# A change to a kernel

A Trainium2 kernel in raw Bass. Each change is traced through the code before it is run; then its result is given, and at the end why.

## The inputs

From the reference program:

~~~python
D_MODEL = 1024
BATCH = 1
SEQ = 256
DEPTH = 2
GRID_W = 64
CTX_LEN = 256
EPS = 1e-6
FOURIER_HEADS = 4
FOURIER_HEAD_DIM = D_MODEL // 8
FOURIER_WIDTH = FOURIER_HEADS * FOURIER_HEAD_DIM
HEAD_DIM = 64
N_Q_HEADS = (D_MODEL // 2) // HEAD_DIM
N_KV_HEADS = 2
GQA_GROUP = N_Q_HEADS // N_KV_HEADS
ATTN_WIDTH = N_Q_HEADS * HEAD_DIM
KV_WIDTH = N_KV_HEADS * HEAD_DIM
Q_END = FOURIER_WIDTH + ATTN_WIDTH
IN_WIDTH = Q_END + 2 * KV_WIDTH
MIX_WIDTH = FOURIER_WIDTH + ATTN_WIDTH
WINDOW = 128
BLOCK = 128
ROPE_THETA = 10000.0
POOL_WINDOWS = (2, 4, 8, 16)
POOL_GROUP = D_MODEL // len(POOL_WINDOWS)
FFN_HIDDEN = ((-(-8 * D_MODEL // 3)) + 255) // 256 * 256
N_EVEN = (DEPTH + 1) // 2
N_ODD = DEPTH // 2
DEPTH_2 = 1
DN_HEADS = 8
DN_HEAD_DIM = 128
DN_W = DN_HEADS * DN_HEAD_DIM
DN_CONV = 4
DN_CHUNK = 64
NSA_HEADS = 16
NSA_GROUPS = 4
NSA_REP = NSA_HEADS // NSA_GROUPS
NSA_HEAD_DIM = 64
NSA_W = NSA_HEADS * NSA_HEAD_DIM
NSA_KV_W = NSA_GROUPS * NSA_HEAD_DIM
NEG = -1e30
def setup_inputs(seed=0):
    out = dict(first_inputs(seed))
    for name, value in second_inputs(seed + 1).items():
        if name != "x":
            out[name + "_2"] = value
    return out
def setup_inputs(seed=0):
    import zlib
    import numpy as np
    out = dict(_drawn_inputs(seed))
    spreads = {}
    factors = {'ctx': 2.927,
     'norm_mix_g': 3.026,
     'attn_sink': 64.0,
     'norm_mix_2': 4.391,
     'dn_out_norm_2': 8.0,
     'nsa_q_norm_2': 8.0,
     'nsa_k_norm_cmp_2': 200.0,
     'nsa_k_norm_slc_2': 92.262,
     'nsa_k_norm_win_2': 34.4,
     'cmp_pos_k_2': 8.0,
     'cmp_pos_v_2': 29.736,
     'norm_mlp_2': 12.586}
    for name, (base, spread) in spreads.items():
        noise = np.random.default_rng([zlib.crc32(name.encode()), seed]).standard_normal(out[name].shape)
        drawn = base * np.exp(spread * noise) if base else spread * noise
        out[name] = __import__('jax').numpy.asarray(drawn.astype(out[name].dtype))
    for name, factor in factors.items():
        out[name] = (out[name] * factor).astype(out[name].dtype)
    return out
~~~

## The kernel

This version passes the check below. Parts that the changes do not touch are left out, as marked.

~~~python
from contextlib import ExitStack
import numpy as np
import concourse.bass as bass
from concourse import mybir
F32 = mybir.dt.float32
F32R = mybir.dt.float32r
ALU = mybir.AluOpType
ACT = mybir.ActivationFunctionType
AX = mybir.AxisListType.X
D = 1024
T = 256
KT = 8
EPS = 1e-6
NH0 = 22
NH2 = 32
# ... lines 16 to 40 left out
    for layer in range(2):
# ... lines 42 to 87 left out
NCON = []
# ... lines 89 to 96 left out
class Mark:
# ... lines 98 to 101 left out
    def up(self, *steps):
        self.n += 1
        for s in steps:
            assert self.value.setdefault(s, self.n) == self.n, s
        return self.sem, 1
# ... lines 107 to 110 left out
    def at(self, *step):
        step = step[0] if len(step) == 1 else step
        return self.sem, self.value[step] if self.counted else 0
# ... lines 114 to 116 left out
    def wait_ge(self, sem, value):
        if self.seen.get(id(sem), 0) < value:
            self.seen[id(sem)] = value
            self.eng.wait_ge(sem, value)
# ... lines 121 to 129 left out
    def take(self, *until):
        i = self.n % self.count
        self.n += 1
        before, self.until[i] = self.until[i], until
        return i, before
class Flow:
# ... lines 136 to 175 left out
    def take(self, name, ahead=AHEAD):
        n = self.unit
        c, o, size = UNITS[n]
        assert PLAN[c][0] == name, (name, PLAN[c])
        if o == 0:
            assert c == self.chunk, (name, c, self.chunk)
            self.chunk += 1
        self.unit += 1
        new = self.split_to(n)
        for k in range(n + 1, min(n + ahead + 1, len(UNITS))):
            if k >= self.split:
                if self.uheld[k % NUNIT] or not self.may_load(UNITS[k][0]):
                    break
                new += self.split_to(k)
        self.fetch()
        return n, new
    def done(self, n):
        self.uheld[n % NUNIT] = False
# ... lines 194 to 229 left out
def program(nc, a):
    ctx = ExitStack()
    with ctx:
        area = [ctx]
        def sb(name, shape, dt=F32):
            return area[-1].enter_context(nc.sbuf_tensor("sb_" + name, shape, dt))
        def sem(name):
            return ctx.enter_context(nc.semaphore(name))
# ... lines 238 to 241 left out
        bank = [ctx.enter_context(nc.psum_tensor(f"bank{i}", [128, 512], F32)) for i in range(8)]
        RG, RO, RA = (0, 1, 2), (3, 7), (4, 5, 6)
# ... lines 244 to 253 left out
        con = [sb("con0", [128, NCON[0]]), None, None]
        h = sb("h", [128, KT, T])
        xh = sb("xh", [128, KT, T], F32R)
        xl = sb("xl", [128, KT, T], F32R)
        sq = sb("sq", [128, KT, T])
# ... lines 259 to 272 left out
        ctxr = sb("ctxr", [128, KT, T])
        con[1] = sb("con1", [128, NCON[1]])
        csil = sb("csil", [128, KT, 2])
# ... lines 276 to 283 left out
        xch = sb("xch", [128, KT, T], F32R)
        xcl = sb("xcl", [128, KT, T], F32R)
# ... lines 286 to 300 left out
        con[2] = sb("con2", [128, NCON[2]])
# ... lines 302 to 356 left out
        hh2 = sb("hh2", [128, NH2, T], F32R)
        hl2 = sb("hl2", [128, NH2, T], F32R)
        close()
        def K(name, lo=0, hi=None):
            i, s, e = CON[name]
            return con[i][:, s + lo:(e if hi is None else s + hi)]
        def C(name, lo=0, hi=None):
            s, e = COLS[name]
            return col[:, s + lo:(e if hi is None else s + hi)]
# ... lines 366 to 376 left out
        def unit_of(n):
            c, o, size = UNITS[n]
            return chunk(c)[:, o:o + size], whi[:, n % NUNIT, 0:size], wlo[:, n % NUNIT, 0:size]
        def lo_done(n):
            return lo_dve.at(n)
        ones, ident = K("ones"), K("ident")
# ... lines 383 to 393 left out
        Wl = flat(sq[:, 0:4, :]).rearrange("p (n c) -> p n c", n=16)
        us = qk[:, 0:8, :].rearrange("p h (t d) -> p h t d", t=2)
# ... lines 396 to 403 left out
        def ps_of(step):
            return bank[bank_of.get(step, 0)]
        def ta_of(step):
            return tmp[:, act_tmp.get(step, 0), :]
        def tv_of(step):
            return tmp[:, 3 + dve_tmp.get(step, 0), :]
        def tensor_program(te):
            P, F = Waiter(te), Flow()
            turn, until_of = {}, {}
            def take(of, step, *until):
                b = of[turn.get(of, 0) % len(of)]
                turn[of] = turn.get(of, 0) + 1
                for mark, s in until_of.get(b, ()):
                    P.wait_ge(*mark.at(s))
                until_of[b] = until
                bank_of[step] = b
                return bank[b]
            def mm3(out, wh, wl, rh, rl, start, stop, skip=False):
                te.matmul(out, wh, rh, start=start, stop=False, skip_group_check=skip)
                te.matmul(out, wh, rl, start=False, stop=False, skip_group_check=skip)
                return te.matmul(out, wl, rh, start=False, stop=stop, skip_group_check=skip)
            def product(n, rh, rl, ready, out):
                _, hi, lo = unit_of(n)
                P.wait_ge(*lo_done(n))
                for k in range(KT):
                    P.wait_ge(*dve.at(ready, k))
                    c = slice(k * 128, (k + 1) * 128)
                    end = mm3(out, hi[:, c], lo[:, c], rh[:, k, :], rl[:, k, :], k == 0, k == KT - 1)
                F.done(n)
                return end
            def column_sums(out, src, c, ones_):
                for t in range(2):
                    end = te.matmul(out(t), src[:, c + t * 128:c + (t + 1) * 128], ones_, start=True, stop=True)
                return end
            def mean_square(norm, k):
                if k == 0:
                    for t in range(2):
                        take(RA, ("ms", norm, t), (act, ("sd", norm)))
                P.wait_ge(*act.at("sq", norm, k))
                for t in range(2):
# ... lines 444 to 465 stand in the diff
                F.used(F.raw("adaT0"))
                c = F.raw("ada0")
                w = chunk(c)
                P.wait_ge(*landed(c))
                P.wait_ge(*act.at("csil"))
                for k in (2 * i, 2 * i + 1):
                    for e in range(2):
                        o = (k % 2) * 1024 + e * 512
                        end = te.matmul(ps_of(("row", e))[0:2, :], csil[:, k, :], w[:, o:o + 512], start=k == 0, stop=k == KT - 1)
                end.then_inc(*pe.up(("ada0", i)))
                F.used(c)
                if i == 1:
                    P.wait_ge(s_con0, 16)
                    for k in range(KT):
                        mean_square("mix0", k)
            ps = take(RA, "shift", (dve, "shift"))
            P.wait_ge(*act.at("row", 1))
            for j in range(8):
                end = te.transpose(ps[:, 2 * j:2 * j + 2], fTrow[:, j * 128:(j + 1) * 128], ident[0:2, 0:2])
            end.then_inc(*pe.up("shift"))
            for k in range(KT):
                mean_square("ctx", k)
            spread("mix0")
            def rotate(n):
                P.wait_ge(*act.at("qraw", n))
                P.wait_ge(s_con1, 16)
                ps = take(RA, ("rot", n), (dve, ("rotated", n)))
# ... lines 493 to 495 left out
            for n in range(4):
                u, _ = F.take("mixin")
                ps = take(RG, ("q", n), (act, ("qraw", n)))
                product(u, xh, xl, "mix0", ps[:, 0:T]).then_inc(*pe.up(("q", n), ("unit", u)))
# ... lines 500 to 503 left out
                if n == 1:
                    spread("ctx")
            rotate(3)
            for j in range(4):
                u, _ = F.take("mixin")
                ps = take(RG, ("f", j), (act, ("f", j)))
                product(u, xh, xl, "mix0", ps[:, 0:T]).then_inc(*pe.up(("f", j), ("unit", u)))
# ... lines 511 to 513 left out
            ps = take(RG, ("q", 4), (act, ("qraw", 4)))
            product(u, xh, xl, "mix0", ps[:, 0:T]).then_inc(*pe.up(("q", 4)))
            ps = take(RG, "kc", (act, "kc"))
            product(u, xch, xcl, "ctx", ps[:, 0:T]).then_inc(*pe.up("kc", ("unit", u)))
            rotate(4)
            u, _ = F.take("mixin")
            _, hi, lo = unit_of(u)
            P.wait_ge(*lo_done(u))
            for e, (rh, rl) in enumerate(((xh, xl), (xch, xcl))):
                for t in range(2):
                    ps = take(RG, ("v", e, t), (act, ("v", e, t)))
                    q = slice(t * 128, (t + 1) * 128)
                    for k in range(KT):
                        c = slice(k * 128, (k + 1) * 128)
                        end = mm3(ps[:, 0:128], rh[:, k, q], rl[:, k, q], hi[:, c], lo[:, c], k == 0, k == KT - 1)
                    end.then_inc(*pe.up(("v", e, t), ("unit", u)) if (e, t) == (1, 1) else pe.up(("v", e, t)))
            F.done(u)
            def scores0(i):
                j, t = PAIRS0[i]
                two = [take(RA if i < 4 else RAS, ("s", i, u), (dve, ("smax", i, u))) for u in range(2)]
# ... lines 534 to 536 left out
                for part in range(2):
                    for u in range(2):
                        p = slice(64 * u, 64 * u + 64)
                        end = te.matmul(two[u][:, part * T:(part + 1) * T], qT[p, j, t * 128:(t + 1) * 128], kT[p, part, :], start=True, stop=True)
                end.then_inc(*pe.up(("s", i)))
            def turn0(i):
                for u in range(2):
                    P.wait_ge(*pool.at("dg0", i))
                    ps = take(RA if i < 2 else RAS, ("pt", i, u), (act, ("pt", i, u)))
# ... lines 546 to 548 left out
            def values0(i):
# ... lines 550 to 554 left out
                for k in range(4):
                    for u in range(2):
                        o = ps_of(("o", j))[64 * u:64 * u + 64, t * 128:(t + 1) * 128]
                        end = te.matmul(o, v0[:, k // 2, k % 2, 64 * u:64 * u + 64], PTs[:, i % 2, u, k * 128:(k + 1) * 128],
                                        start=k == 0, stop=k == 3, skip_group_check=True)
                end.then_inc(*pe.up(("pv", i)))
            def fourier_features(hd, w):
                for t in range(2):
                    ps = take(RG, ("g", hd, t), (act, ("g", hd, t)))
                    P.wait_ge(*act.at("f", hd))
                    te.matmul(ps[:, 0:T], fT[:, hd, t * 128:(t + 1) * 128], w[:, 0:T], start=True, stop=True).then_inc(*pe.up(("g", hd, t)))
            def fourier_tokens(hd, w):
                ps = take(RG, ("fo", hd), (dve, ("a", hd)))
# ... lines 568 to 577 left out
            for i in range(N0 + 3):
                if i < N0:
                    scores0(i)
                if 0 <= i - 2 < N0:
                    turn0(i - 2)
                if 0 <= i - 1 < 4:
                    fourier_tokens(i - 1, w)
                    if i == 4:
                        F.used(c_dft)
                if i < 4:
                    fourier_features(i, w)
                if 0 <= i - 3 < N0:
                    values0(i - 3)
                if 2 <= i < 10:
                    F.used(F.raw("adaT0"))
            for j in range(8):
                u, _ = F.take("mixout")
                ps = take(RG, ("mo", j), (dve, ("h", "ffn0", j)))
                product(u, ah, al, "a", ps[:, 0:T]).then_inc(*pe.up(("mo", j), ("unit", u)))
            mean_square_rest("ffn0")
            pe.note("layer0")
            spread("ffn0")
            def swiglu(layer, norm, after):
                F.past(EXTRA[2][0])
                later = iter(ADA_LATER[layer])
                def ada_later():
                    of, _ = next(later)
# ... lines 605 to 611 stand in the diff
                        ada_later()
                pe.note(("x", norm))
                n = 0
                for j in range(8):
                    ps = take(RG, ("down", layer, j), (dve, ("h", after, j)))
                    for k in range(NH0):
                        if n % 8 == 0:
                            u, _ = F.take(f"w2_{layer}")
                            _, hi, lo = unit_of(u)
                            P.wait_ge(*lo_done(u))
                        P.wait_ge(*dve.at("hid", layer, k))
                        c = slice((n % 8) * 128, (n % 8 + 1) * 128)
                        end = mm3(ps[:, 0:T], hi[:, c], lo[:, c], hh[:, k, :], hl[:, k, :], k == 0, k == NH0 - 1)
                        steps = [("unit", u)] * (n % 8 == 7) + [("down", layer, j)] * (k == NH0 - 1)
                        if steps:
                            end.then_inc(*pe.up(*steps))
                        if n % 8 == 7:
                            F.done(u)
                            if n % 16 == 15 and ADA_DOWN[layer](n // 16):
                                ada_later()
                        n += 1
                mean_square_rest(after)
                pe.note(("hid", layer))
                spread(after)
            swiglu(0, "ffn0", "mix1")
            for g in range(4):
                if g % 2 == 0:
                    u, _ = F.take("poolw", 1)
                    _, hi, lo = unit_of(u)
                    P.wait_ge(*lo_done(u))
                for t in range(2):
                    ps = take(RG, ("z", g, t), (act, ("z", g, t)))
                    q = slice(t * 128, (t + 1) * 128)
                    for c in range(2):
                        P.wait_ge(*dve.at("mix1", 2 * g + c))
                        o = (g % 2) * 512 + c * T
                        end = mm3(ps[:, 0:T], xh[:, 2 * g + c, q], xl[:, 2 * g + c, q], hi[:, o:o + T], lo[:, o:o + T], c == 0, c == 1)
                    end.then_inc(*pe.up(("z", g, t), ("unit", u)) if g % 2 and t else pe.up(("z", g, t)))
                if g % 2:
                    F.done(u)
# ... lines 652 to 655 left out
            for j in range(8):
                ps = take(RG, ("pool", j), (dve, ("h", "ffn1", j)))
# ... lines 658 to 668 left out
            for k in range(KT):
# ... lines 670 to 672 left out
            _, hi, lo = unit_of(u)
            P.wait_ge(*lo_done(u))
            for t in range(2):
                ps = take(RG, ("gt", t), (dve, ("gt", t)))
                q = slice(t * 128, (t + 1) * 128)
                for k in range(KT):
                    P.wait_ge(*dve.at("mix2", k))
                    c = slice(k * 64, (k + 1) * 64)
                    end = mm3(ps[:, 0:64], xh[:, k, q], xl[:, k, q], hi[:, c], lo[:, c], k == 0, k == KT - 1)
                end.then_inc(*pe.up(("gt", t), ("unit", u)) if t else pe.up(("gt", t)))
            F.done(u)
            def f1_squares(j):
                ps = take(RA, ("hs", j), (act, ("hsd", j)))
                hs = ps[:, 0:8].rearrange("p (t c) -> p t c", t=2)
                for e in range(2):
                    P.wait_ge(*act.at("f1sq", j - 1 + e))
                    end = column_sums(lambda t: hs[:, t, 2 * e:2 * e + 2], sq[:, (j - 1 + e) % 4, :], 0, heads2)
                end.then_inc(*pe.up(("hs", j)))
            def f1_spread(j):
                ps = take(RA, ("hb", j), (dve, ("nq", j)))
                P.wait_ge(*dve.at("hrs", j))
                for e in range(2):
                    for t in range(2):
                        o = e * T + t * 128
                        for u, p in enumerate(HALVES):
                            c = 2 * e + u
                            end = te.matmul(ps[p, o:o + 128], columns(hdev[:, j // 2 % 2, t, c:c + 1], 64), ident, start=True, stop=True)
                end.then_inc(*pe.up(("hb", j)))
            def f1(j):
                u, _ = F.take("f1")
                ps = take(RG, ("f1", j), (act, ("f1", j)))
                product(u, xh, xl, "mix2", ps[:, 0:T]).then_inc(*pe.up(("f1", j), ("unit", u)))
# ... lines 705 to 710 left out
            def hidden(e):
                ps = take(RO, ("hidden", e), (act, ("hidden", e)))
                P.wait_ge(*dve.at("blocks", e))
                for half in range(2):
# ... lines 715 to 717 left out
                    for l in range(16):
                        ll = 16 * half + l
                        p = HALVES[ll % 2]
                        end = te.matmul(ps[p, 0:128], bk[:, ll, :], w[:, l * 128:(l + 1) * 128], start=ll < 2, stop=ll >= 30, skip_group_check=True)
                    end.then_inc(*pe.up(("cw1", 2 * e + half)))
                    F.used(c)
            def compressed(e):
                ps = take(RA, ("hidT", e), (dve, ("hidT", e)))
# ... lines 726 to 728 left out
            def compressed2(e):
                P.wait_ge(*dve.at("gelu", e))
                if e == 0:
                    ps = take(RA, "kcmp", (dve, "kcn"))
                    te.matmul(ps[:, 0:60], C("w2k"), hx[:, 1, :], start=True, stop=True).then_inc(*pe.up("kcmp"))
                    ps = take(RA, "kcsq", (dve, "kcvar"))
                    P.wait_ge(*act.at("kcsq"))
                    te.matmul(ps[:, 0:60], blk, hx[:, 2, :], start=True, stop=True).then_inc(*pe.up("kcsq"))
                else:
                    ps = take(RA, "vcmp", (dve, "vcx"))
# ... lines 739 to 742 left out
            def cmp_scores(t):
                two = [take((RA, RO)[t], ("cs", t, u), (dve, ("cs", t, u))) for u in range(2)]
# ... lines 745 to 751 left out
            def cmp_turn(t):
                P.wait_ge(*dve.at("pc", t))
                ps = take(RA, ("ptc", t), (act, ("ptc", t)))
                for g in range(4):
                    end = te.transpose(ps[:, g * 128:(g + 1) * 128], pcs[:, t, 4 * g:4 * g + 4, :].rearrange("p r c -> p (r c)"), ident)
                end.then_inc(*pe.up(("ptc", t)))
            def ns_scores(i):
                aa, r, e = PAIRS2[i]
                n = aa * 4 + r
                two = [take((RO, RA, RAS)[min(i, 2)], ("ns", i, u), (dve, ("nsmax", i, u))) for u in range(2)]
                P.wait_ge(*dve.at("nq", n))
                P.wait_ge(*dve.at("nq", 8 + 2 * e + aa))
                for lo, hi, keys in ((0, 128, 128), (128, 384, T)):
                    for u in range(2):
                        p = slice(64 * u, 64 * u + 64)
                        q = nq[p, n, 0:128] if lo == 0 else nq[p, n, 128:T]
                        end = te.matmul(two[u][:, lo:hi], q, ksw[p, 2 * e + aa, 0:keys], start=True, stop=True)
# ... lines 769 to 776 left out
            def ns_values(i):
# ... lines 778 to 782 left out
                if e == 0:
                    P.wait_ge(*dve.at("vcx"))
                    P.wait_ge(*act.at("ptc", 1))
                    for u in range(2):
                        te.matmul(o[u][:, 0:T], vcx[32 * r:32 * r + 15, u * 2 + aa, :],
                                  ptc[32 * r:32 * r + 15, u * 2 + aa, :, :].rearrange("p t q -> p (t q)"),
                                  start=True, stop=False, skip_group_check=True)
                P.wait_ge(*act.at("npt", i, 1))
                P.wait_ge(*act.at("vsw", 1, 1))
                for k, (lo, first, last) in enumerate(((0, 0, T), (128, T, 384))):
                    for u in range(2):
                        g = 2 * aa + u
                        end = te.matmul(o[u][:, lo:T], vsw[:, e, k, g * 64:g * 64 + 64], pt2[:, i % 2, u, first:last],
                                        start=False, stop=(e, k) == (1, 1), skip_group_check=True)
                end.then_inc(*pe.up(("npv", i)))
            def values2(e):
                two = [take(RG, ("vsw", e, t), (act, ("vsw", e, t))) for t in range(2)]
                for k in range(KT):
                    if k % 4 == 0:
                        u, _ = F.take("tm1")
                        _, hi, lo = unit_of(u)
                        P.wait_ge(*lo_done(u))
                    c = slice((k % 4) * T, (k % 4 + 1) * T)
                    for t in range(2):
                        q = slice(t * 128, (t + 1) * 128)
                        end = mm3(two[t][:, 0:T], xh[:, k, q], xl[:, k, q], hi[:, c], lo[:, c], k == 0, k == KT - 1)
                    if k % 4 == 3:
                        end.then_inc(*pe.up(("unit", u), ("vsw", e)) if k == 7 else pe.up(("unit", u)))
                        F.done(u)
# ... lines 812 to 842 left out
            def f2_later(s):
# ... lines 844 to 846 left out
                if j < 16 and j % 2:
                    ps = take(RAS, ("qks", j), (dve, ("qkv", j)))
                    for e in range(2):
                        P.wait_ge(*act.at("qksq", j - 1 + e))
                        end = column_sums(lambda t: ps[:, 2 * t + e:2 * t + e + 1], sq[:, j % 8 - 1 + e, :], 0, ones[:, 0:1])
                    end.then_inc(*pe.up(("qks", j)))
                if j >= 16:
                    P.wait_ge(*dve.at("conv", j))
                    ps = take(RAS, ("vt", j), (act, ("vt", j)))
                    for t in range(2):
                        end = te.transpose(ps[:, t * 128:(t + 1) * 128], sq[:, j % 8, t * 128:(t + 1) * 128], ident)
                    end.then_inc(*pe.up(("vt", j)))
            step = 2
            for s, j in enumerate(F2):
                if STEPS2[s]:
                    attn_head(step)
                u, _ = F.take("f2")
                ps = take(RGS, ("f2", j), (dve, ("f2", j)))
                product(u, xh, xl, "mix2", ps[:, 0:T]).then_inc(*pe.up(("f2", j), ("unit", u)))
                f2_later(s)
                if STEPS2[s]:
                    attn_tail(step)
                    step += 1
# ... lines 870 to 872 left out
            def fill_z(j):
                u, _ = F.take("f3")
                ps = take(RO, ("zz", j), (dve, ("zz", j)))
                product(u, xh, xl, "mix2", ps[:, 0:T]).then_inc(*pe.up(("zz", j), ("unit", u)))
            def gated(name, j, rh, rl, ready, of):
                ps = take(of, (name, j), (dve, (name, j)))
                u, _ = F.take(name)
                product(u, xh, xl, "mix2", ps[:, 0:T]).then_inc(*pe.up((name, j, 0), ("unit", u)))
                u, _ = F.take(name)
                product(u, rh, rl, ready, ps[:, T:2 * T]).then_inc(*pe.up((name, j, 1), ("unit", u)))
            fillers = iter(range(16))
            def fill(n=1):
                for _ in range(n):
                    j = next(fillers)
# ... lines 887 to 890 left out
            def decay(hd):
                ps = take(RA, ("decay", hd), (act, ("decay", hd)))
                P.wait_ge(*dve.at("rg", hd))
                r = rg[:, hd % 2, :]
                te.matmul(ps[:, 0:T], K("mgt"), r[:, 0:T], start=True, stop=False, skip_group_check=True)
                te.matmul(ps[:, 128:T], ones, r[:, T:384], start=False, stop=True, skip_group_check=True)
                te.matmul(ps[:, T:384], K("mgt"), r[:, T:384], start=True, stop=True, skip_group_check=True).then_inc(*pe.up(("decay", hd)))
            def products(hd):
                kT_, qT_ = qk[:, 8 + hd, :], qk[:, hd, :]
                P.wait_ge(*dve.at("conv", 7))
                ps = take(RG, ("qkp", hd), (dve, ("Mq", hd)))
                te.matmul(ps[:, 0:T], kT_[:, 0:128], qT_, start=True, stop=True)
                te.matmul(ps[:, T:384], kT_[:, 128:T], qT_[:, 128:T], start=True, stop=True).then_inc(*pe.up(("qkp", hd)))
                ps = take(RG, ("kkp", hd), (dve, ("W", hd)))
# ... lines 905 to 913 left out
            def level_first(n):
                P.wait_ge(*pool.at("mask", 0, n))
                ps = take(RA, ("first", n), (dve, ("X", 0, n)))
                for c in range(4):
                    for p in HALVES:
                        end = te.matmul(ps[p, c * 64:(c + 1) * 64], Wl[p, 4 * n + c, :], ident[p, p], start=True, stop=True)
                end.then_inc(*pe.up(("first", n)))
            def level_up(lv, n):
                ps = take(RA, ("lup", lv, n), (act, ("M", lv, n)))
# ... lines 923 to 932 left out
            def level_down(lv, n):
                P.wait_ge(*act.at("M", lv, n))
                P.wait_ge(*dve.at("Y", lv - 1, n))
                ps = take(RG, ("ldown", lv, n), (dve, ("Y", lv, n)))
                if lv < 6:
                    for c in range(4):
                        m = slice(c * 64, (c + 1) * 64)
                        for p in HALVES if lv < 5 else HALVES[0:1]:
                            te.matmul(ps[p, m], XY[p, n, 1, c, :], Msb[p, n, m], start=True, stop=True)
                    for c in range(4):
                        m = slice(c * 64, (c + 1) * 64)
                        for p in HALVES:
                            end = te.matmul(ps[p, T + c * 64:T + (c + 1) * 64], Msb[p, n, m], XY[p, n, 1, c, :], start=True, stop=True)
                else:
                    for c in range(4):
                        m = slice(c * 64, (c + 1) * 64)
# ... lines 949 to 959 left out
            for t in range(2):
                for g in range(2):
                    ps = take(RA, ("u", t, g), (dve, ("u", t, g)))
# ... lines 963 to 972 left out
                if t == 0:
                    for g in range(2):
                        ps = take(RA, ("wu", g), (dve, ("v2", g)))
                        P.wait_ge(*dve.at("u", 0, g))
                        for c in range(4):
                            hd = 4 * g + c
                            end = te.matmul(ps[:, c * 128:(c + 1) * 128], Wc[:, hd, :], us[:, hd, 0, :], start=True, stop=True)
                        end.then_inc(*pe.up(("wu", g)))
                    fill()
            for p2 in range(4):
                ps = take(RG, ("od", p2), (dve, ("od", p2)))
                for e in range(2):
# ... lines 985 to 987 left out
                    te.matmul(ps[:, e * T:(e + 1) * T], us[:, hd, 0, :], Mq[:, hd, 0:T], start=True, stop=False, skip_group_check=True)
                    end = te.matmul(ps[:, e * T + 128:(e + 1) * T], us[:, hd, 1, :], Mq[:, hd, T:384], start=False, stop=True, skip_group_check=True)
                end.then_inc(*pe.up(("od", p2)))
                if p2 == 0:
                    sums = take(RO, "odss", (dve, "odvar"))[:, 0:16].rearrange("p (t n) -> p t n", t=2)
                P.wait_ge(*act.at("odsq", p2))
                for e in range(2):
                    hd = 2 * p2 + e
                    end = column_sums(lambda t: sums[:, t, hd:hd + 1], sq3[:, p2 % 3, :], e * T, ones[:, 0:1])
                end.then_inc(*pe.up(("odss", p2)))
            pe.note("delta")
            fill()
            for p2 in range(4):
                fill((1, 1, 2, 2)[p2])
                ps = take(RA, ("odb", p2), (dve, ("on2", p2)))
                P.wait_ge(*dve.at("odrs"))
                for e in range(2):
                    for t in range(2):
                        o = e * T + t * 128
                        end = te.matmul(ps[:, o:o + 128], columns(odev[:, t, 2 * p2 + e:2 * p2 + e + 1]), ident, start=True, stop=True)
                end.then_inc(*pe.up(("odb", p2)))
            for j in range(8):
                gated("gd", j, odh, odl, "od_", RG)
            pe.note(("x", "mix2"))
            for j in range(8):
                u, _ = F.take("wout2")
                ps = take(RG, ("res", j), (dve, ("h", "mlp2", j)))
                product(u, mxh, mxl, "mx", ps[:, 0:T]).then_inc(*pe.up(("res", j), ("unit", u)))
            mean_square_rest("mlp2")
# ... lines 1017 to 1023 stand in the diff
            n = 0
            for j in range(8):
                ps = take(RG, ("mdown", j), (dve, ("out", j)))
                for k in range(NH2):
                    if n % 8 == 0:
                        u, _ = F.take("down")
                        _, hi, lo = unit_of(u)
                        P.wait_ge(*lo_done(u))
                    P.wait_ge(*dve.at("mhid", k))
                    c = slice((n % 8) * 128, (n % 8 + 1) * 128)
                    end = mm3(ps[:, 0:T], hi[:, c], lo[:, c], hh2[:, k, :], hl2[:, k, :], k == 0, k == NH2 - 1)
                    if n % 8 == 7:
                        end.then_inc(*pe.up(("unit", u), ("mdown", j)) if k == NH2 - 1 else pe.up(("unit", u)))
                        F.done(u)
                    n += 1
            assert F.chunk == len(PLAN) and F.unit == len(UNITS)
        def scalar_program(sc):
            A, F = Waiter(sc), Flow()
            temps = Turns(3)
            def temp(step, *until):
                i, before = temps.take(*until)
                for mark, s in before:
                    A.wait_ge(*mark.at(s))
                act_tmp[step] = i
                return tmp[:, i, :]
            def split(units):
                for n in units:
                    x, hi, _ = unit_of(n)
                    A.wait_ge(*landed(UNITS[n][0]))
                    if n >= NUNIT:
                        A.wait_ge(*pe.at("unit", n - NUNIT))
                    sc.activation(hi, x, ACT.Copy).then_inc(*hi_done.up(n))
            def weights(name, ahead=AHEAD):
                n, new = F.take(name, ahead)
                split(new)
                F.done(n)
            def square(norm, k, src, landed_, free):
                if k == 0:
                    A.wait_ge(s_con0, 16)
                    sc.activation(warm[:, :], ones[:, 0:1], ACT.Sqrt).then_inc(*act.up())
# ... lines 1064 to 1066 left out
                sc.activation(sq[:, k, :], src[:, k, :], ACT.Square).then_inc(*act.up(("sq", norm, k)))
            def deviation(norm):
                d = dev[:, NORMS.index(norm), :]
                A.wait_ge(*pe.at("ms", norm))
                if norm in ("mix0", "ctx", "mix2"):
# ... lines 1072 to 1075 left out
            def upper(norm, shift, hi, free=None):
                if free:
                    A.wait_ge(*pe.at(free))
                for k in range(KT):
                    A.wait_ge(*dve.at("r", norm, k))
                    r = tv_of((norm, k))
                    if shift is not None:
                        sc.activation(hi[:, k, :], r, ACT.Identity, bias=shift[:, k:k + 1]).then_inc(*act.up(("xh", norm, k)))
                    else:
                        sc.activation(hi[:, k, :], r, ACT.Copy).then_inc(*act.up(("xh", norm, k)))
            sc.dma_start(col[:, :], a["cols"]).then_inc(s_col, 16)
            sc.dma_start(con[0][:, :], a["con0"]).then_inc(s_con0, 16)
# ... lines 1088 to 1092 left out
            for i in range(4):
                F.used(F.raw("adaT0"))
                F.used(F.raw("ada0"))
                if i == 1:
                    for k in range(KT):
                        square("mix0", k, h, (s_x, 16), None)
                    deviation("mix0")
# ... lines 1100 to 1102 left out
            for k in range(KT):
                square("ctx", k, ctxr, (s_ctx, 16), ("ms", "mix0"))
            split(F.split_to(0))
            upper("mix0", mods[:, 0, 0:8], xh)
            split(F.split_to(2))
            deviation("ctx")
# ... lines 1109 to 1116 left out
            upper("ctx", cmod[:, 0:8], xch)
# ... lines 1118 to 1133 left out
            for i in range(N0 + 3):
# ... lines 1135 to 1151 left out
                if 0 <= i - 2 < N0:
                    if i - 2 < 2:
                        A.wait_ge(*dve.at("ctx", 7))
# ... lines 1155 to 1166 left out
            for j in range(8):
                weights("mixout")
                square("ffn0", j, h, dve.at("h", "ffn0", j), ("ms", "ctx"))
            act.note("layer0")
            def swiglu(layer, norm, after, free):
                F.past(EXTRA[2][0])
                deviation(norm)
                upper(norm, mods[:, layer, 24:32], xh, free)
                later = iter(ADA_LATER[layer])
                def ada_later():
                    of, _ = next(later)
# ... lines 1178 to 1184 left out
                for j in range(NH0):
                    weights(f"w13_{layer}")
                    weights(f"w13_{layer}")
# ... lines 1188 to 1205 left out
            upper("mix1", mods[:, 1, 0:8], xh, ("x", "ffn0"))
# ... lines 1207 to 1219 left out
            for k in range(KT):
                square("mix2", k, h, dve.at("h", "mix2", k), ("ms", "fin"))
            deviation("mix2")
            upper("mix2", None, xh, ("x", "ffn1"))
            A.wait_ge(*pe.at("block1"))
            A.wait_ge(*dve.at("block1"))
            sc.dma_start(con[2][:, :], a["con2"]).then_inc(s_con2, 16)
# ... lines 1227 to 1242 left out
            def f1(j):
# ... lines 1244 to 1257 left out
                sc.activation(sq[:, j % 4, :], ps, ACT.Square).then_inc(*act.up(("f1sq", j)))
# ... lines 1259 to 1334 left out
            def f2_later(s):
# ... lines 1336 to 1346 left out
                if 0 <= s - 1 < 24:
# ... lines 1348 to 1351 left out
                    if j < 16:
# ... lines 1353 to 1355 left out
                        sc.activation(sq[:, j % 8, :], src, ACT.Square).then_inc(*act.up(("qksq", j)))
            step = 2
# ... lines 1358 to 1451 left out
            for j in range(NH2):
# ... lines 1453 to 1455 left out
                A.wait_ge(*pe.at("mup", j))
                sc.activation(temp(("relu", j), (dve, ("mhid", j))), ps_of(("mup", j))[:, 0:T], ACT.Relu).then_inc(*act.up(("mup", j)))
# ... lines 1458 to 1464 left out
        def vector_program(ve):
# ... lines 1466 to 1473 left out
            def split(units):
                for n in units:
                    x, hi, lo = unit_of(n)
                    V.wait_ge(*hi_done.at(n))
                    ve.tensor_tensor(lo, x, hi.bitcast(F32), ALU.subtract).then_inc(*lo_dve.up(n))
# ... lines 1479 to 1486 left out
            def apply(norm, src, scale, shift, hi, lo):
# ... lines 1488 to 1490 left out
                for k in range(KT + 1):
                    if k < KT:
                        ve.scalar_tensor_tensor(temp((norm, k), (norm, k)), src[:, k, :], scale[:, k:k + 1], r,
                                                ALU.mult, ALU.mult).then_inc(*dve.up(("r", norm, k), *[("used", norm)] * (k == KT - 1)))
                    if k > 0:
                        V.wait_ge(*act.at("xh", norm, k - 1))
                        x, y = tv_of((norm, k - 1)), hi[:, k - 1, :].bitcast(F32)
                        if shift is not None:
                            ve.scalar_tensor_tensor(lo[:, k - 1, :], x, shift[:, k - 1:k], y, ALU.add, ALU.subtract).then_inc(*dve.up((norm, k - 1)))
                        else:
                            ve.tensor_tensor(lo[:, k - 1, :], x, y, ALU.subtract).then_inc(*dve.up((norm, k - 1)))
# ... lines 1502 to 1514 left out
            def residual(norm, j, step, gate):
                V.wait_ge(*pe.at(step, j) if isinstance(step, str) else pe.at(*step, j))
# ... lines 1517 to 1590 left out
            def lower0(j, step):
                V.wait_ge(*act.at("ah", j))
                ve.tensor_tensor(al[:, j, :], ps_of(step)[:, 0:T], ah[:, j, :].bitcast(F32), ALU.subtract).then_inc(*dve.up(("a", j)))
# ... lines 1594 to 1636 left out
                    ve.tensor_tensor(r, r, ps_of(("up", layer, j))[:, T:2 * T], ALU.mult).then_inc(*dve.up(("prod", layer, j)))
# ... lines 1638 to 1658 left out
            ve.tensor_tensor(gcol[:, :], mods[:, 1, 16:24], C("ps"), ALU.mult).then_inc(*dve.up("gcol"))
# ... lines 1660 to 1673 left out
            for k in range(KT):
                ve.scalar_tensor_tensor(h[:, k, :], h[:, k, :], C("fg")[:, k:k + 1], ps_of(("spread", "fin"))[:, 0:T],
                                        ALU.mult, ALU.mult).then_inc(*dve.up(("h", "mix2", k), *[("used", "fin")] * (k == KT - 1)))
# ... lines 1677 to 1905 left out
            step = 2
# ... lines 1907 to 2051 left out
            for j in range(NH2):
# ... lines 2053 to 2056 left out
                V.wait_ge(*act.at("mup", j))
# ... lines 2058 to 2064 left out
        def gpsimd_program(gp):
# ... lines 2066 to 2070 left out
            def sums(norm):
                for k in range(1, KT - 1):
                    G.wait_ge(*act.at("sq", norm, k))
                    if k > 1:
                        G.wait_ge(*pool.at("sum", norm, k - 1))
                    gp.tensor_tensor(sq[:, 0, :], sq[:, 0, :], sq[:, k, :], ALU.add).then_inc(*pool.up(("sum", norm, k)))
            for i in range(N0):
                total = st[:, 64 + 2 * i:66 + 2 * i].unsqueeze(2).to_broadcast([128, 2, 128])
                G.wait_ge(*dve.at("w", i))
                if i == 0:
                    G.wait_ge(*dve.at("ctx", 7))
                if i > 1:
                    G.wait_ge(*pe.at("pt", i - 2, 1))
                gp.tensor_tensor(dg0[:, i % 2, :, :], ident.unsqueeze(1).to_broadcast([128, 2, 128]), total, ALU.mult).then_inc(*pool.up(("dg0", i)))
# ... lines 2085 to 2092 left out
            for i in range(N2):
# ... lines 2094 to 2097 left out
                gp.tensor_tensor(dg2[:, i % 2, :, :], ident.unsqueeze(1).to_broadcast([128, 4, 128]), x, ALU.mult).then_inc(*pool.up(("dg2", i)))
# ... lines 2099 to 2126 left out
        def sync_program(sp):
            S = Waiter(sp)
            def consumed(c):
                name, i, _, split = PLAN[c]
                if split:
                    S.wait_ge(*lo_done(LAST_UNIT[c]))
# ... lines 2133 to 2153 left out
            for c in range(len(PLAN)):
                if c == 8:
                    sp.dma_start(ctxr[:, :, :], a["ctxT"]).then_inc(s_ctx, 16)
                if c == 13:
                    sp.dma_start(con[1][:, :], a["con1"]).then_inc(s_con1, 16)
# ... lines 2159 to 2162 left out
        for walk, _ in engines:
# ... lines 2164 to 2240 left out
    end = np.arange(15) * 16 + 31
# ... lines 2242 to 2264 left out
def pool_tables():
    out = np.zeros((4, 128, 2, 256), np.float32)
    t = np.arange(256)
    for g, w in enumerate((2, 4, 8, 16)):
        lo, hi = np.clip(t - w // 2, 0, 256), np.clip(t + w // 2, 0, 256)
# ... lines 2270 to 2292 left out
    cut = lambda s, n: w[:, s:s + n]
# ... lines 2294 to 2354 left out
~~~

## The check

Each version is built for the chip and then run in the instruction-level simulator with its race detector on. The run must end, and the outputs must be finite and agree with the reference within bounds. A version can fail by a data race, a semaphore race, a deadlock, NaN or inf, wrong values, a read of memory that it has not written, or a refusal by the build. The simulator fills memory that was never written with NaN and refuses most reads of bytes that still belong to an earlier tile. The race detector takes semaphore waits and drains, with what follows from them, as order. Queue order serves between TensorE's matmuls and transposes, except in the row-tile case below; on another engine it does not order a compute instruction's write after an earlier compute instruction's read, whatever the distance. It also counts as data races, when nothing orders them, two engines on one PSUM bank and 32-partition quadrant, reads included; two matmuls from different row tiles of one tiling mode into one bank and quadrant; and two Pool instructions in which different Q7 cores both read or both write the same 16 partitions, the cores being counted from each operand's start partition. A wait on an engine's compute instruction covers its earlier compute instructions. Most reads of SBUF or PSUM bytes last written under another tensor's name are refused, padding included.

## Change 1, to the kernel above

~~~diff
--- before.py
+++ after.py
@@ -444,22 +444,49 @@
                     end = te.matmul(ps_of(("ms", norm, t))[:, t:t + 1], sq[:, k, t * 128:(t + 1) * 128], ones[:, 0:1], start=k == 0, stop=k == KT - 1)
                 if k == KT - 1:
                     end.then_inc(*pe.up(("ms", norm)))
+            idles = iter(range(100))
+            def idle(n):
+                for _ in range(n):
+                    ps = take(RA, ("idle", next(idles)))
+                    te.matmul(ps[:, 0:T], ident, con[0][:, 0:T], start=True, stop=True)
             def mean_square_rest(norm):
                 ps = take(RA, ("ms", norm, 0), (act, ("sd", norm)))
                 bank_of[("ms", norm, 1)] = bank_of[("ms", norm, 0)]
                 P.wait_ge(*pool.at("sum", norm, KT - 2))
                 for t in range(2):
-                    q = slice(t * 128, (t + 1) * 128)
-                    te.matmul(ps[:, t:t + 1], sq[:, 0, q], ones[:, 0:1], start=True, stop=False)
-                    P.wait_ge(*act.at("sq", norm, KT - 1))
-                    end = te.matmul(ps[:, t:t + 1], sq[:, KT - 1, q], ones[:, 0:1], start=False, stop=True)
+                    te.matmul(ps[:, t:t + 1], sq[:, 0, t * 128:(t + 1) * 128], ones[:, 0:1], start=t == 0, stop=False, skip_group_check=True)
+                idle(2)
+                P.wait_ge(*act.at("sq", norm, KT - 1))
+                for t in range(2):
+                    end = te.matmul(ps[:, t:t + 1], sq[:, KT - 1, t * 128:(t + 1) * 128], ones[:, 0:1], start=False, stop=True, skip_group_check=True)
                 end.then_inc(*pe.up(("ms", norm)))
             def spread(norm):
                 ps = take(RO, ("spread", norm), (dve, ("used", norm)))
+                idle(2 * (norm not in ("mix0", "ctx")))
                 P.wait_ge(*dve.at("rs", norm))
                 for t in range(2):
                     end = te.matmul(ps[:, t * 128:(t + 1) * 128], columns(dev[:, NORMS.index(norm), t:t + 1]), ident, start=True, stop=True)
                 end.then_inc(*pe.up(("spread", norm)))
+                idle(2 * (norm not in ("mix0", "ctx")))
+            def opening(name, norm, outs, steps):
+                us = [F.take(name)[0] for _ in outs]
+                for u in us:
+                    P.wait_ge(*lo_done(u))
+                for k in range(KT):
+                    c = slice(k * 128, (k + 1) * 128)
+                    P.wait_ge(*act.at("xh", norm, k))
+                    for u, (out, clear) in zip(us, outs):
+                        _, hi, lo = unit_of(u)
+                        te.matmul(out, hi[:, c], xh[:, k, :], start=clear and k == 0, stop=False, skip_group_check=True)
+                        te.matmul(out, lo[:, c], xh[:, k, :], start=False, stop=False, skip_group_check=True)
+                    P.wait_ge(*dve.at(norm, k))
+                    for u, (out, _), step in zip(us, outs, steps):
+                        _, hi, _ = unit_of(u)
+                        end = te.matmul(out, hi[:, c], xl[:, k, :], start=False, stop=k == KT - 1, skip_group_check=True)
+                        if k == KT - 1:
+                            end.then_inc(*pe.up(step, ("unit", u)))
+                for u in us:
+                    F.done(u)
             for e in range(2):
                 take(RG, ("row", e), (act, ("row", e)))
             for i in range(4):
@@ -605,7 +632,9 @@
                     F.used(F.raw(f"adaT{of}"))
                 for j in range(NH0):
                     ps = take(RG, ("up", layer, j), (dve, ("prod", layer, j)))
-                    for e in range(2):
+                    if j == 0:
+                        opening(f"w13_{layer}", norm, [(ps[:, 0:T], True), (ps[:, T:2 * T], False)], [("up", layer, 0, e) for e in range(2)])
+                    for e in range(2 if j else 0):
                         u, _ = F.take(f"w13_{layer}")
                         product(u, xh, xl, norm, ps[:, e * T:(e + 1) * T]).then_inc(*pe.up(("up", layer, j, e), ("unit", u)))
                     if ADA_UP[layer](j):
@@ -1017,7 +1046,9 @@
             pe.note("block2")
             spread("mlp2")
             F.past(len(PLAN))
-            for j in range(NH2):
+            up01 = [take(RG, ("mup", j), (act, ("mup", j)))[:, 0:T] for j in range(2)]
+            opening("up", "mlp2", [(ps, True) for ps in up01], [("mup", j) for j in range(2)])
+            for j in range(2, NH2):
                 u, _ = F.take("up")
                 ps = take(RG, ("mup", j), (act, ("mup", j)))
                 product(u, xh, xl, "mlp2", ps[:, 0:T]).then_inc(*pe.up(("mup", j), ("unit", u)))
~~~

### Trace

1. Hunks in order.
 - `idle(n)`: fp32 matmuls of `ident` by `con[0][:, 0:T]` into RA banks (4, 5, 6). No semaphore increment, and an empty `until`.
 - `mean_square_rest`: the two columns share one clear (`start=t == 0`), two idles follow, and the wait on `("sq", norm, 7)` moves before the second pair.
 - `spread`: two idles before the `rs` wait and two after, except for mix0 and ctx.
 - `opening`: two weight units held together, k outermost; it waits on act `("xh", norm, k)`, then dve `(norm, k)`.
 - swiglu j = 0: `opening` into both halves of one bank.
 - Final up: `opening` for j = 0, 1 into two RG banks; the loop then starts at 2.

2. Operands of `idle`. Is `con[0]` 256 wide and loaded? `ones` is read after `P.wait_ge(s_con0, 16)`. `ident` is read in `shift` and in `spread("mix0")`, before the first TensorE wait on `s_con1`. So both belong to con0. `ones` serves as a 128-column stationary operand in `decay`, and `ident` is 128 columns, so con0 has at least 256. `sc.dma_start(con[0][:, :], a["con0"])` fills it whole. The first idle comes at ffn0, long after the wait. Both operands are F32, and the output is [128, 256] fp32, 1 KiB, inside one bank.

3. Idle names: `range(100)`. `mean_square_rest` is printed for ffn0, the two `after` norms and mlp2; ffn1 is probably another, giving about 10 idles. About six spreads with four each give 24. About 34 is under 100. The iterator is made anew on each walk of `tensor_program`.

4. Does an idle overwrite a live bank? `take` waits on every mark in `until_of[b]` before returning, so the earlier reader has finished. The idle leaves `until_of[b] = ()`. The next owner is again TensorE and only writes after a TensorE write; the Trainium skill's PSUM page says matmuls start and complete in program order. No engine reads an idle result. The contraction is the full 128 rows, so it is not another row tile of the 64-row mode. No collision arises here.

5. Bank trips in `mean_square_rest`. With ms on bank 4, say, `idle(2)` gets 5 and 6; RA has exactly three, so the open sums on 4 are untouched. `spread` then idles on 4 and 5. For 4, `take` waits on act `("sd", norm)`. Can that wait be circular? `sd` needs pe `("ms", norm)`, already issued, and in the printed swiglu code ScalarE runs `deviation(norm)` before that norm's `upper`, so it can fire. After the spread matmuls come 6 and 4. The spread result sits in RO (3 or 7), which idles never use. For mix2, ms takes two RA banks, and the idles take the third and then the first, again waiting only on `sd`.

6. Could an RA bank be held across the new idles by work needing later TensorE issue? In swiglu, TensorE's `ada_later` is visible whole: `of, _ = next(later)` and `F.used(...)`, with no PSUM. The printed RA steps (`shift`, `rot`, `s`, `pt`) have `until` marks on consumption of work already issued. Later the RA rotation changes phase; a pair such as `kcmp` then `kcsq`, where the first's release needs the second, still gets two successive banks, hence different ones. RAS is defined on an omitted line, but waits go by physical bank through `until_of`, and readers go through `ps_of`.

7. Bits in `mean_square_rest`. t = 0: the start matmul clears the bank, writes column 0 and sets its bit. t = 1: `start=False` on column 1, bit clear, so it overwrites. The sq 7 pair finds both bits set and adds. M = 128 covers all quadrants in each case. `sq[:, 0]` is covered by pool `("sum", norm, 6)`, and `sq[:, 7]` by the moved act wait, which precedes both readers. The increment on the last matmul covers the earlier ones by completion order.

8. Bits in `opening` for swiglu. k = 0: unit u0 clears and writes columns 0:256; its lo product adds. Unit u1 has `clear` False, and columns 256:512 have clear bits, so hi overwrites and lo adds. The xl products add. At k = 3 everything is `start=False`; at k = 7 each unit's last matmul carries `pe.up(step, ("unit", u))`. No second clear hits the bank. The three products per k match `mm3` in content, only in another order.

9. Reads in `opening`. `xh[:, k]` is written by act with `("xh", norm, k)`, which `upper` raises for every k. `xl[:, k]` is written by dve with `(norm, k - 1)` one trip later, for all 8 k. Both units' split weights are covered by `lo_done(u)`, a dve instruction after its wait on `hi_done`, so whi is covered too.

10. Does a reader of `("up", layer, 0, 0)` collide with u1's last matmul in the same bank? The act lines are omitted. Before the change the e = 0 increment was followed by the whole e = 1 product in the same bank, so a reader starting on e = 0 would have had 24 matmuls to meet; the race detector passed that. The final wait must therefore be on e = 1 or its equivalent, and that increment is on the last matmul in the bank.

11. Deadlock in swiglu: TensorE needs u0 and u1 split before anything. Act runs `upper` first, then `weights` twice in a row, so both hi splits are issued without waiting on TensorE's result for j = 0. A split of k waits on pe `("unit", k - NUNIT)`. If that is u0, then k is past u1, so u1's split was already issued. TensorE then finishes u0.

12. Deadlock in the final up: act's loop, mostly omitted, seems to take one `up` unit and then wait on `("mup", 0)`, which TensorE gives only after u1. Is u1 split by then? `Flow.take` at u0 looks `ahead=AHEAD` and adds `split_to(k)` for u1 unless its slot is held or `may_load` refuses. The wout2 units are done, so slots are free, and TensorE's `F.past(len(PLAN))` precedes the opening. Poolw passes an explicit 1, so the default is presumably larger. Act's own `past` and the value of AHEAD are unprinted; this stays the main open point, leaning safe.

13. Two units held in TensorE's Flow: `take(u1)` only stops its lookahead earlier at u0's slot, and `new` is unused by TensorE. `done` follows for both. Takes total 2 + 30 = 32, so the final assertion on units holds.

14. `up01`: two successive RG takes give two distinct banks, each cleared by its own start. Relu on mup 0 touches another bank than u1's last write. j = 3 returns to the first bank after act `("mup", 0)`.

15. No certain fault was found. The riskiest access is the second half-bank's `start=False` at k = 0, closed by u0's clear just before it in TensorE order. The unseen lookahead in the final up leaves a small chance of deadlock. The forecast is a pass.

Verdict before the run: it passes the check (chance of passing: 80 in 100).

### Result

The version passed the check. It also gave the right result on a Trainium2 chip.

## Why change 1 passed

A near version deadlocked:

~~~text
DeadlockException: Deadlock detected!
simulate(): machine quiescent with 39 timeline(s) still parked — deadlock:
  core 0 I-10485: parked on SemWait { wait: SyncWait { sync_type: semaphore, id: 102, ant_name: Some("s_dve"), wait_mode: sem_ge_imm, wait_value: Some(22), wait_reg: None }, receive_overhead_ns: 8 }
  core 0 I-12399: parked on SemWait { wait: SyncWait { sync_type: semaphore, id: 100, ant_name: Some("s_pe"), wait_mode: sem_ge_imm, wait_value: Some(8), wait_reg: None }, receive_overhead_ns: 11 }
[cut]
~~~

From that version to this one:

~~~diff
--- before.py
+++ after.py
@@ -463,10 +463,10 @@
             def spread(norm):
                 ps = take(RO, ("spread", norm), (dve, ("used", norm)))
-                idle(2)
+                idle(2 * (norm not in ("mix0", "ctx")))
                 P.wait_ge(*dve.at("rs", norm))
                 for t in range(2):
                     end = te.matmul(ps[:, t * 128:(t + 1) * 128], columns(dev[:, NORMS.index(norm), t:t + 1]), ident, start=True, stop=True)
                 end.then_inc(*pe.up(("spread", norm)))
-                idle(2)
+                idle(2 * (norm not in ("mix0", "ctx")))
             def opening(name, norm, outs, steps):
                 us = [F.take(name)[0] for _ in outs]
~~~

The place most easily broken is `idle` inside `spread("mix0")`. RA is `(4, 5, 6)`. The mix0 sums take banks 4 and 5, `"shift"` takes 6, and the ctx sums take 4 and 5 again, held until `(act, ("sd", norm))` for ctx. Two idles there would take 6 and then 4, so TensorE would wait for `("sd", "ctx")` before issuing the mix0 spread.

ScalarE runs `upper("mix0", mods[:, 0, 0:8], xh)` before `deviation("ctx")`. `upper` waits on `dve.at("r", norm, k)`, and the vector engine's mix0 `apply` needs that spread. This closes a cycle.

`idle(2 * (norm not in ("mix0", "ctx")))` removes it. The message fits: counting printed `pe.up` calls gives four `ada0`, `ms` mix0, `shift`, `ms` ctx, then `spread` mix0 as the eighth, so I-12399, parked on `s_pe` at 8, awaits exactly that spread. The `s_dve` 22 wait is likely ScalarE's in `upper`; the message does not name it.

In the printed swiglu and mix2 code, ScalarE runs `deviation(norm)` before that norm's `upper`, so an idle waiting on that `sd` can be served. The deciding rule, that a take waits for its bank's last release, comes from the code. `opening` is also sound: one clear per bank, both units taken before the waits.

The trace in hindsight. The forecast was right. Step 5 decided most of it: it tested whether a bank's `sd` wait could be circular, and its bank rotation for the later norms recounts correctly. It did so only for a norm waiting on its own `sd`. The mix0 and ctx exclusion, noted in step 1, was never tested, although there bank 4 is held for a different norm's `sd`. Step 6's list of RA steps leaves out the ctx sums as well.

Step 10 inferred the reader's wait from omitted ScalarE lines. Step 12 guessed AHEAD and ScalarE's loop. The pass settles, for the checker, that neither failed; the chip run gave the right result too.

To carry over. When filler matmuls take banks from a shared rotation, check at each call which bank they get and whether its release, in the releasing engine's program order, comes after work that needs the instruction the filler precedes.
